# A change to a kernel

A Trainium2 kernel in raw Bass. Each change is traced through the code before it is run; then its result is given, and at the end why.

## The inputs

From the reference program:

~~~python
D_MODEL = 1024
BATCH = 1
SEQ = 512
DEPTH = 1
MEM_LEN = 256
D_MIX = D_MODEL
DN_HEAD_DIM = 128
DN_HEADS = (D_MIX // 2) // DN_HEAD_DIM
D_DN = DN_HEADS * DN_HEAD_DIM
D_RG = D_MIX - D_DN
RG_BLOCKS = 4
RG_BLOCK_W = D_RG // RG_BLOCKS
RG_C = 8.0
CONV_WIDTH = 4
CHUNK = 64
XA_HEADS = 4
XA_HEAD_DIM = D_MODEL // XA_HEADS
N_EXPERTS = 32
TOP_K = 4
D_FF = D_MODEL
SWIGLU_LIMIT = 7.0
SWIGLU_ALPHA = 1.702
MOE_BLOCK = 128
EPS = 1e-6
kernel_name = "hybrid_deltanet_rglru_memxattn_moe"
~~~

The reference program's inputs, by name, type and shape:

~~~text
x: float32 [1, 512, 1024]
mem: float32 [1, 256, 1024]
norm_mix: float32 [1, 1024]
w_in: float32 [1, 1024, 3080]
dn_conv: float32 [1, 4, 1536]
dn_a_log: float32 [1, 4]
dn_dt_bias: float32 [1, 4]
dn_norm: float32 [1, 128]
rg_conv: float32 [1, 4, 512]
rg_conv_b: float32 [1, 512]
rg_w_a: float32 [1, 4, 128, 128]
rg_b_a: float32 [1, 4, 128]
rg_w_x: float32 [1, 4, 128, 128]
rg_b_x: float32 [1, 4, 128]
rg_lambda: float32 [1, 512]
w_out: float32 [1, 1024, 1024]
norm_cross: float32 [1, 1024]
norm_mem: float32 [1, 1024]
w_cq: float32 [1, 1024, 1024]
w_ckv: float32 [1, 1024, 2048]
w_co: float32 [1, 1024, 1024]
norm_moe: float32 [1, 1024]
w_router: float32 [1, 1024, 32]
b_router: float32 [1, 32]
w_gate: float32 [1, 32, 1024, 1024]
b_gate: float32 [1, 32, 1024]
w_up: float32 [1, 32, 1024, 1024]
b_up: float32 [1, 32, 1024]
w_down: float32 [1, 32, 1024, 1024]
b_down: float32 [1, 32, 1024]
norm_final: float32 [1024]
~~~

## The kernel

This version passes the check below. Parts that the changes do not touch are left out, as marked.

~~~python
# ... lines 1 to 3 stand in the diff
ALU = mybir.AluOpType
ACT = mybir.ActivationFunctionType
AX_X = mybir.AxisListType.X
F32 = mybir.dt.float32
BF16 = mybir.dt.bfloat16
F32R = mybir.dt.float32r
I32 = mybir.dt.int32
U32 = mybir.dt.uint32
P = 128
EPS = 1e-6
GELU_C = 0.7978845608028654
def build_layer(nc, x, mem, norm_mix, w_in, dn_conv, dn_a_log, dn_dt_bias, dn_norm, rg_conv, rg_conv_b,
# ... lines 16 to 18 left out
    T, D = x.shape[1], x.shape[2]
    NT = T // P
    KT = D // P
    HALF = KT // 2
    H = dn_a_log.shape[1]
    M = mem.shape[1]
    MT = M // P
    XH = 4
    XD = D // XH
    E = w_router.shape[2]
# ... lines 29 to 46 stand in the diff
        def sem(name):
            return ctx.enter_context(nc.semaphore(name))
        ps = ctx.enter_context(nc.psum_tensor("ps", [P, 8, 512], F32))
        def quarters(bank):
            return ps[:, bank, :].rearrange("p (c f) -> p c f", c=4)
        resid = sb("resid", [P, NT, D])
# ... lines 53 to 56 left out
        ring = sb("ring", [P, 3, KT, D])
        ident = sb("ident", [P, P])
# ... lines 59 to 64 left out
        brt = sb("brt", [P, E])
        small = sb("small", [P, 320])
        ones3 = sb("ones3", [3, P], BF16)
        codes = sb("codes", [1, MAXB], I32)
        experts = sb("experts", [1, MAXB], I32)
# ... lines 70 to 76 stand in the diff
        with ExitStack() as dense:
            act_t = dense.enter_context(nc.sbuf_tensor("act_t", [P, KT, T], F32))
# ... lines 79 to 95 stand in the diff
            at[0] += n
# ... lines 97 to 99 left out
        ss = cols(14)
# ... lines 101 to 126 left out
        tmp = ring[:, 2, :, :].rearrange("p k d -> p (k d)").rearrange("p (a f) -> p a f", f=T)
        a_m, x_m, kdec = tmp[:, 0:4], tmp[:, 4:8], tmp[:, 8:12]
        as_m, q_m = tmp[:, 12:14], tmp[:, 14:16]
        vnew, state = tmp[:, 12, :], tmp[:, 13, :]
# ... lines 131 to 138 stand in the diff
        w_in_slot = [sem(f"w_in_slot{i}") for i in range(6)]
        par_in, ba_in, rgw_in, small_in, bias_in = (sem(n) for n in ("par_in", "ba_in", "rgw_in", "small_in", "bias_in"))
        consts_ready, par_clear = sem("consts_ready"), sem("par_clear")
        par_t, par_ready = sem("par_t"), sem("par_ready")
        xn_ready, tr_done, tr_evac = sem("xn_ready"), sem("tr_done"), sem("tr_evac")
# ... lines 144 to 147 left out
        proj_done, tap_ready, tile_done, sig_ready, silu_done = (sem(n) for n in ("proj_done", "tap_ready", "tile_done", "sig_ready", "silu_done"))
# ... lines 149 to 162 left out
        o_mm, co_mm, h2_ready = sem("o_mm"), sem("co_mm"), sem("h2_ready")
        hn_out = [sem(f"hn_out{i}") for i in range(2)]
# ... lines 165 to 180 stand in the diff
            return [v[h, :, :, c0:c0 + D] for h in range(2)]
        C_BA = 4 * H * P
        FRONT = [front(w_in, 0), front(w_in, D), front(w_in, C_BA + 2 * H),
                 front(w_out, 0), front(w_ckv, 0), front(w_ckv, D), front(w_cq, 0), front(w_co, 0)]
        NF = len(FRONT)
        W_QK, W_VZ, W_RXY, W_OUT, W_CK, W_CV, W_CQ, W_CO = range(NF)
        SLOT = [m % 2 for m in range(NF)]
# ... lines 188 to 223 left out
        A_DN = A_RG + H
        A_H1 = A_DN + NT
# ... lines 226 to 228 left out
        expert_w = [w[0].rearrange("e (h p k) n -> e h p k n", h=2, p=P) for w in (w_gate, w_up, w_down)]
        GM = 2
        base = [16 * SLOT.count(s) for s in range(3)]
        @block.sync
        def _(sp):
# ... lines 234 to 237 left out
            for m in range(NF):
# ... lines 239 to 244 left out
                for h in range(2):
                    s = 2 * SLOT[m] + h
                    sp.dma_start(ring[:, SLOT[m], HALF * h:HALF * (h + 1), :], FRONT[m][h]).then_inc(w_in_slot[s], 16)
                if m == W_QK:
                    sp.dma_start(dtb, dn_dt_bias.to_broadcast([P, H])).then_inc(small_in, 16)
# ... lines 250 to 277 stand in the diff
                e = sp.value_load(experts[0:1, bass.ds(n + 1, 1)], min_val=0, max_val=E - 1)
                for j in range(3):
                    if j == 2:
# ... lines 281 to 295 stand in the diff
                sp.dma_start(ring[:, :, :, :].rearrange("p a k d -> p (a k) d")[:, 4 * t:4 * t + 4, :], y_tok[t]).then_inc(y_in[t], 16)
            for t in range(NT):
                sp.wait_ge(fin_ready, t + 1)
                sp.dma_start(out[0, t * P:(t + 1) * P, :], resid[:, t, :]).then_inc(out_sent, 16)
            sp.wait_ge(out_sent, 16 * NT)
        @block.gpsimd
        def _(pool):
            chain = [0]
            def link(ins):
                chain[0] += 1
                ins.then_inc(pool_c, 1)
                pool.wait_ge(pool_c, chain[0])
# ... lines 308 to 326 left out
            for j in range(22):
                if j + 2 >= F_POOL:
                    pool.wait_ge(wfl_ready, j + 2)
                    pool.wait_ge(wfh_ready, j + 3)
                    pool.tensor_tensor(parts_of(j + 2, 1), piece(j + 2), parts_of(j + 2, 0), ALU.subtract).then_inc(wfl_ready, 1)
                if j < 12:
# ... lines 333 to 339 stand in the diff
                    else:
                        link(pool.tensor_tensor(b_f, b_f, b_part[j // 2], ALU.subtract))
                if j == 4:
                    pool.tensor_copy(b_part[2], b_f).then_inc(bias_split, 1)
# ... lines 344 to 346 left out
            for h in range(H):
                pool.wait_ge(decay_ready, 3 * h + 2)
                pool.affine_select(out=quart(a_m[:, h]), in_=quart(a_m[:, h]), compare_op=ALU.is_ge, fill=0.0,
                                   base=-1, pattern=[[0, 4], [-1, P]], channel_multiplier=1).then_inc(masked_ready, 1)
                pool.affine_select(out=quart(qkt[:, h]), in_=quart(qkt[:, h]), compare_op=ALU.is_ge, fill=0.0,
                                   base=0, pattern=[[0, 4], [1, P]], channel_multiplier=-1).then_inc(masked_ready, 1)
# ... lines 353 to 373 left out
            pool.wait_ge(co_mm, 1)
# ... lines 375 to 385 left out
            link(pool.tensor_scalar(ef[:, 32:64], ef[:, 0:E], float(CAP * P), None, ALU.mult))
            link(pool.tensor_copy(ef[:, 96:99], it_i[:, 96:99]))
# ... lines 388 to 408 stand in the diff
            def take(col, table, at):
                return pool.tensor_tensor(idx[:, col:col + 1], table[:, at], zero_i, ALU.add)
            for c in range(2):
                if c > 0:
                    pool.wait_ge(xgt_done, c)
                link(take(0, tok_tab, slice(CAP * c, CAP * c + 1)))
                gather()
            take(1, row_tab, slice(0, 1)).then_inc(row_ready, 1)
            pool.wait_ge(codes_ready, 1)
            n_blocks = pool.value_load(nblocks[0:1, 0:1], min_val=E, max_val=MAXB - 3)
            with pool.Fori(0, n_blocks) as n:
                code1 = pool.value_load(codes[0:1, bass.ds(n + 1, 1)], min_val=0, max_val=E * CAP)
                code2 = pool.value_load(codes[0:1, bass.ds(n + 2, 1)], min_val=0, max_val=E * CAP)
                pool.wait_ge(xgt_done, n + 2)
                stand(4)
                take(0, tok_tab, bass.ds(code2, 1)).then_inc(stood, 1)
                pool.wait_ge(stood, n + 2)
                stand(1)
                gather()
                pool.wait_ge(y_ready, n * 2 + 2)
                stand(2)
# ... lines 430 to 436 stand in the diff
                take(1, row_tab, bass.ds(code1, 1)).then_inc(row_ready, 1)
        @block.scalar
        def _(act):
            chain = [0]
            def link(ins):
                chain[0] += 1
                ins.then_inc(act_c, 1)
                act.wait_ge(act_c, chain[0])
# ... lines 445 to 458 left out
            def norm_rows(src, s, waits=()):
                for w in waits:
                    act.wait_ge(*w)
                if s >= 2:
                    act.wait_ge(tr_done, 2 * (s - 1))
                link(act.activation(xn[:, s % 2], src, ACT.Square, accum_out=ss[:, s:s + 1]))
                act.activation(rms[:, s:s + 1], ss[:, s:s + 1], ACT.Sqrt, scale=1.0 / D, bias=eps_t).then_inc(stat_ready, 1)
                act.wait_ge(rstd_ready, s + 1)
                act.activation(xn[:, s % 2], src, ACT.Copy, scale=rstd[:, s:s + 1]).then_inc(xn_ready, 1)
            def piece_hi(f):
# ... lines 469 to 474 left out
                act.activation(parts_of(f, 0), piece(f), ACT.Copy).then_inc(wfh_ready, 1)
            def normed_hi(s, src):
                t = (s if s < NT else s - MT) % NT
                act.wait_ge(tr_evac, 2 * (s + 1))
                act.activation(act_hi[:, :, t * P:(t + 1) * P], src[:, :, t * P:(t + 1) * P], ACT.Copy).then_inc(ah_ready, 1)
# ... lines 480 to 486 left out
            piece_hi(0)
# ... lines 488 to 494 stand in the diff
            def tap(j, r, nj, bias):
# ... lines 496 to 498 left out
                if bias is None:
                    act.activation(chan[:, j], ps[:, j % 6], ACT.Copy, scale=w3).then_inc(tap_ready, 1)
                else:
                    act.activation(chan[:, j], ps[:, j % 6], ACT.Identity, scale=w3, bias=bias).then_inc(tap_ready, 1)
            def sigmoid_of(j):
                act.wait_ge(tile_done, j + 1)
                if j >= 2:
                    act.wait_ge(silu_done, j - 1)
                act.activation(extra[:, 4 + j % 2], chan[:, j], ACT.Sigmoid).then_inc(sig_ready, 1)
# ... lines 508 to 513 left out
            for j in range(24):
# ... lines 515 to 522 left out
                if 12 <= j < 16:
                    act.wait_ge(proj_done, j + 1)
                    act.wait_ge(silu_done, min(j - 1, 12))
                    if j - 2 >= 12:
                        act.wait_ge(tile_done, j - 1)
                    act.activation(extra[:, 4 + j % 2], ps[:, j % 6], ACT.Sigmoid).then_inc(sig_ready, 1)
                if j in (11, 14):
                    i = (11, 14).index(j)
                    act.wait_ge(l2_evac, 4 * i + 4)
                    act.activation(chan[:, 16 + 4 * i:20 + 4 * i], chan[:, 16 + 4 * i:20 + 4 * i], ACT.Sqrt, scale=float(P) if i == 0 else 1.0,
# ... lines 533 to 535 left out
                    tap(j, R_RCONV, 4, par[:, R_RCB + j - 16:R_RCB + j - 15])
# ... lines 537 to 543 stand in the diff
                    act.wait_ge(yt_ready, j - 19)
                    act.activation(extra[:, 6 + j % 2], extra[:, 6 + j % 2], ACT.Tanh, scale=GELU_C).then_inc(tanh_ready, 1)
# ... lines 546 to 550 left out
            for n in range(4):
                for g in range(2):
                    act.wait_ge(gate_mm, 2 * n + g + 1)
                    r = (R_BA if g == 0 else R_BX) + n
                    act.activation(act_t[:, 4 * g + n], ps[:, 6 + g], ACT.Sigmoid, bias=par[:, r:r + 1]).then_inc(ri_ready, 1)
# ... lines 556 to 659 left out
            for t in range(NT):
# ... lines 661 to 665 left out
                for h in range(XH):
                    c = 4 * (t % 2) + h
                    act.activation(pr[:, h], scv[:, h], ACT.Exp, scale=XD ** -0.5, bias=nmx[:, c:c + 1],
                                   accum_out=rsum[:, c:c + 1]).then_inc(ex_ready, 1)
# ... lines 670 to 672 left out
            for i in range(8):
                act.wait_ge(o_mm, i + 1)
# ... lines 675 to 683 stand in the diff
                if c in (8, 10):
                    norm_h2(c // 2 - 4)
            norm_h2(2)
            norm_h2(3)
# ... lines 688 to 735 stand in the diff
            pe.wait_ge(consts_ready, 3)
            pe.wait_ge(par_in, 16 * 11)
            pe.transpose(ps[:, 7, 0:P], par_rows[:], ident[:]).then_inc(par_t, 1)
            def transposes(s):
                pe.wait_ge(xn_ready, s + 1)
                for b in range(2):
                    bank = 2 * (s % 2) + 4 + b
# ... lines 743 to 748 left out
                    last.then_inc(tr_done, 1)
# ... lines 750 to 982 left out
            for t in range(NT):
# ... lines 984 to 987 left out
                pe.wait_ge(h2_ready, 5)
# ... lines 989 to 991 left out
            pe.wait_ge(oh_ready, 1)
# ... lines 993 to 995 left out
                pe.matmul(ps[:, 1, u * E:NT * E], ones[:], extra[:, 3, 0:(NT - u) * E], start=False, stop=(u == NT - 1))
# ... lines 997 to 1004 stand in the diff
                last.then_inc(xgt_done, 1)
            for j in range(NT * TOPK):
# ... lines 1007 to 1009 left out
                last = pe.matmul(ps[:, 3, 0:E * CAP], oh_pos[:, j], oh_blk[:, j], start=(j == 0), stop=(j == NT * TOPK - 1))
# ... lines 1011 to 1063 stand in the diff
        def _(dve):
            chain = [0]
            def link(ins):
                chain[0] += 1
                ins.then_inc(dve_c, 1)
                dve.wait_ge(dve_c, chain[0])
# ... lines 1070 to 1074 left out
            def evac_t(s, gain, dst):
                for b in range(2):
                    dve.wait_ge(tr_done, 2 * s + b + 1)
# ... lines 1078 to 1082 left out
            def piece_lo(f):
                dve.wait_ge(wfh_ready, f + 1)
                dve.tensor_tensor(parts_of(f, 1), piece(f), parts_of(f, 0), ALU.subtract).then_inc(wfl_ready, 1)
            def normed_lo(t, count, src):
                dve.wait_ge(ah_ready, count)
                ts = slice(t * P, (t + 1) * P)
                dve.tensor_tensor(act_lo[:, :, ts], src[:, :, ts], act_hi[:, :, ts], ALU.subtract).then_inc(al_ready, 1)
# ... lines 1090 to 1097 left out
            piece_lo(0)
# ... lines 1099 to 1105 stand in the diff
            link(dve.tensor_scalar(sp_in[:, 16:20], par[:, R_LAM:R_LAM + 4], -1.0, None, ALU.mult))
            dve.scalar_tensor_tensor(out=sp_s, in0=sp_in, scalar=-1.0, in1=sp_in, op0=ALU.mult, op1=ALU.max).then_inc(sp_ready, 1)
            dve.wait_ge(exp_small, 1)
            link(dve.tensor_scalar(sp_s, sp_e, 2.0, None, ALU.add))
# ... lines 1110 to 1316 left out
                evac_h2(t)
# ... lines 1318 to 1325 stand in the diff
            topi = extra[:, 5, 64:96].bitcast(U32)
# ... lines 1327 to 1334 left out
            dve.tensor_tensor(gates[:], t4[:, :, 0:4], t4[:, :, 0:1].to_broadcast([P, NT, TOPK]), ALU.subtract).then_inc(top_ready, 1)
            ef = extra[:, 1, :]
            it_i = extra[:, 0, :].bitcast(I32)
            oh = extra[:, 6, :].rearrange("p (t k e) -> p t k e", t=NT, k=TOPK)
# ... lines 1339 to 1344 left out
            for t in range(NT):
                last = dve.tensor_reduce(mask[:, t], oh[:, t].rearrange("p k e -> p e k"), AX_X, ALU.add)
            last.then_inc(oh_ready, 1)
            dve.wait_ge(gexp_ready, 1)
# ... lines 1349 to 1356 stand in the diff
                                   ef[:, 32:64].unsqueeze(1).to_broadcast([P, NT, E]), ALU.add))
            for t in range(NT):
                last = dve.tensor_tensor(oh[:, t], oh[:, t], posp[:, t:t + 1].to_broadcast([P, TOPK, E]), ALU.mult)
# ... lines 1360 to 1383 left out
            dve.tensor_reduce(extra[:, 7, 484:485], rank, AX_X, ALU.add).then_inc(tab_step, 1)
# ... lines 1385 to 1390 left out
            dve.tensor_scalar(tok_tab, row_tab, 2, None, ALU.arith_shift_right).then_inc(tab_step, 1)
            dve.wait_ge(tab_mm, 2)
            dve.wait_ge(iota_ready, 1)
            link(dve.tensor_scalar(extra[0:1, 7, 486:486 + N_MORE], ps[0:1, 4, 0:N_MORE], float(E * CAP), None, ALU.add))
# ... lines 1395 to 1439 stand in the diff
            for t in range(NT + 1):
                if t < NT:
                    dve.wait_ge(y_in[t], 16)
                    for k in range(TOPK):
                        ins = dve.scalar_tensor_tensor(out=resid[:, t], in0=yv[:, 4 * t + k], scalar=gates[:, t, k:k + 1], in1=resid[:, t],
                                                       op0=ALU.mult, op1=ALU.add)
                        ins.then_inc(comb_ready if k == TOPK - 1 else tail_c, 1)
                        if k < TOPK - 1:
                            dve.wait_ge(tail_c, 3 * t + k + 1)
# ... lines 1449 to 1475 left out
~~~

## The check

Each version is built for the chip and then run in the instruction-level simulator with its race detector on. The run must end, and the outputs must be finite and agree with the reference within bounds. A version can fail by a data race, a semaphore race, a deadlock, NaN or inf, wrong values, a read of memory that it has not written, or a refusal by the build. The simulator fills memory that was never written with NaN and refuses most reads of bytes that still belong to an earlier tile.

## Change 1, to the kernel above

~~~diff
--- before.py
+++ after.py
@@ -1,3 +1,4 @@
+import math
 from contextlib import ExitStack
 import concourse.bass as bass
 from concourse import mybir
@@ -29,18 +30,19 @@
     TOPK = 4
     N_ROW = T * TOPK
     CAP = NT
-    NSPLIT = 4
+    NSPLIT = 6
     MAXB = 50
     N_MORE = MAXB - E
     GU = 2 * KT
     N_POOL = 10
-    SPLIT = GU + HALF
+    SPLIT = GU + KT
     NOBODY = 1 << 20
+    CLIP = 7.0 / (1.0 + math.exp(-1.702 * 7.0))
     LEVELS = [1, 2, 4, 8, 16, 32, 64]
     assert D == 1024 and T == 512 and H == 4 and M == 256 and E == 32
     hn_rows = nc.dram_tensor("hn_rows", [T, D], F32, kind="Internal").ap()
     y_rows = nc.dram_tensor("y_rows", [N_ROW, D], F32, kind="Internal").ap()
-    bias_parts = nc.dram_tensor("bias_parts", [E, 3, 3 * D], BF16, kind="Internal").ap()
+    bias_parts = nc.dram_tensor("bias_parts", [E, 3, 2 * D], BF16, kind="Internal").ap()
     with ExitStack() as ctx:
         def sb(name, shape, dt=F32):
             return ctx.enter_context(nc.sbuf_tensor(name, shape, dt))
@@ -70,7 +72,6 @@
         nblocks = sb("nblocks", [1, 2], I32)
         gates = sb("gates", [P, NT, TOPK])
         guard = sb("guard", [1, 8])
-        gain_moe = sb("gain_moe", [P, KT])
         idx = sb("idx", [P, 2], I32)
         xn = sb("xn", [P, 2, D])
         extra = sb("extra", [P, 8, T])
@@ -79,17 +80,26 @@
             chan = dense.enter_context(nc.sbuf_tensor("chan", [P, 24, T], F32))
         with ExitStack() as attention:
             act_hi = attention.enter_context(nc.sbuf_tensor("act_hi", [P, KT, T], F32R))
-        wsp = sb("wsp", [P, NSPLIT, 2, D], F32R)
+        wsp = sb("wsp", [P, 4, 2, D], F32R)
         x_hi, x_lo = sb("x_hi", [P, D], F32R), sb("x_lo", [P, D], F32R)
-        hid_hi, hid_lo = sb("hid_hi", [P, HALF * P], F32R), sb("hid_lo", [P, HALF * P], F32R)
-        hid_t = sb("hid_t", [P, HALF * P])
-        y_sb, xg, gt, up = (sb(n, [P, D]) for n in ("y_sb", "xg", "gt", "up"))
-        row_tab, tok_tab = extra[:, 3, P:P + E * CAP + 1].bitcast(I32), extra[:, 3, 264:264 + E * CAP + 1].bitcast(I32)
-        zero_i = extra[:, 3, 500:501].bitcast(I32)
+        hid_hi, hid_lo = sb("hid_hi", [P, D], F32R), sb("hid_lo", [P, D], F32R)
+        wsp_b = sb("wsp_b", [P, 2, 2, D], F32R)
+        tabs = sb("tabs", [P, 2 * E * CAP + 4], I32)
+        row_tab, tok_tab = tabs[:, 0:E * CAP + 1], tabs[:, E * CAP + 1:2 * E * CAP + 2]
+        zero_i = tabs[:, 2 * E * CAP + 2:2 * E * CAP + 3]
+        def split_w(c, part):
+            i = c % NSPLIT
+            return wsp[:, i, part] if i < 4 else wsp_b[:, 5 - i, part]
+        gain_row = chan[:, 16:18, :].rearrange("p a t -> p (a t)")
+        g_prod, g_all = chan[:, 17, :], extra[:, 7, P:2 * P]
+        g_tr = chan[0:E, 16, :]
+        bd_rows = chan[0:E, 18:20, :]
+        row_buf = [chan[:, a:a + 2, :].rearrange("p a t -> p (a t)") for a in (20, 22)]
         oh_pos = chan[:, 8:12, :].rearrange("p a t -> p (a t)").rearrange("p (j f) -> p j f", f=P)
         oh_blk = chan[:, 12:16, :].rearrange("p a t -> p (a t)").rearrange("p (j f) -> p j f", f=E * CAP)
-        bias3 = extra[0:3, 4:7, :].rearrange("p a t -> p (a t)").bitcast(BF16)
-        sig_e = up
+        flat = lambda a: a.rearrange("p a t -> p (a t)")
+        bias3 = flat(extra[0:3, 4:6, :]).bitcast(BF16)
+        y_sb, up, gs, xg = flat(extra[:, 0:2, :]), flat(extra[:, 2:4, :]), flat(extra[:, 6:8, :]), xn[:, 1]
         hid = up
         at = [0]
         def cols(n):
@@ -131,8 +141,8 @@
         y_m, qkt = extra[:, 0:4], extra[:, 4:8]
         def onrm(h):
             return tmp[:, (14, 15, 12, 13)[h]]
-        b_f = extra[0:3 * E, 0:2, :].rearrange("p a t -> p (a t)")
-        b_part = [extra[0:3 * E, u, :].bitcast(BF16) for u in (2, 3, 6)]
+        b_f = extra[0:2 * E, 0:2, :].rearrange("p a t -> p (a t)")
+        b_part = [extra[0:2 * E, u, :].bitcast(BF16) for u in (2, 3, 6)]
         def quart(ap):
             return ap.rearrange("p (c f) -> p c f", c=4)
         x_in = [sem(f"x_in{t}") for t in range(NT)]
@@ -165,16 +175,17 @@
         lg_mm, top_ready, gexp_ready, oh_ready, pos_mm = (sem(n) for n in ("lg_mm", "top_ready", "gexp_ready", "oh_ready", "pos_mm"))
         codes_ready, ohp_ready, ohb_ready, iota_ready = (sem(n) for n in ("codes_ready", "ohp_ready", "ohb_ready", "iota_ready"))
         bias_split, bias_out = sem("bias_split"), sem("bias_out")
-        xg_clear, xg_in, xgt_done, xt_ready = (sem(n) for n in ("xg_clear", "xg_in", "xgt_done", "xt_ready"))
+        xg_in, xgt_done, gain_in, rows_ready = (sem(n) for n in ("xg_in", "xgt_done", "gain_in", "rows_ready"))
         bias3_in = sem("bias3_in")
         tab_step, tab_mm, row_ready = (sem(n) for n in ("tab_step", "tab_mm", "row_ready"))
         hidhi_ready, hidlo_ready = sem("hidhi_ready"), sem("hidlo_ready")
+        bd_mm, bd_added = sem("bd_mm"), sem("bd_added")
         wfh_ready, wfl_ready, wf_used, ah_ready, al_ready = (sem(n) for n in ("wfh_ready", "wfl_ready", "wf_used", "ah_ready", "al_ready"))
-        gt_ready, sg_ready, hid_ready, hidt_done, hidt_ready = (sem(n) for n in ("gt_ready", "sg_ready", "hid_ready", "hidt_done", "hidt_ready"))
+        sg_ready, hid_ready, hidt_done = (sem(n) for n in ("sg_ready", "hid_ready", "hidt_done"))
         down_done, y_ready, y_out = sem("down_done"), sem("y_ready"), sem("y_out")
         y_in = [sem(f"y_in{t}") for t in range(NT)]
         comb_ready, nf_in, fin_ready, out_sent = sem("comb_ready"), sem("nf_in"), sem("fin_ready"), sem("out_sent")
-        stood, hi_ready, lo_ready, split_used, xhi_ready, xlo_ready, bias3_used, down_half, gs_ready, up_ready, tail_c = (sem(n) for n in ("stood", "hi_ready", "lo_ready", "split_used", "xhi_ready", "xlo_ready", "bias3_used", "down_half", "gs_ready", "up_ready", "tail_c"))
+        stood, hi_ready, lo_ready, split_used, xhi_ready, xlo_ready, bias3_used, up_half, gs_ready, up_ready, tail_c = (sem(n) for n in ("stood", "hi_ready", "lo_ready", "split_used", "xhi_ready", "xlo_ready", "bias3_used", "up_half", "gs_ready", "up_ready", "tail_c"))
         block = ctx.enter_context(nc.Block())
         def front(w, c0):
             v = w[0].rearrange("(h k p) n -> h p k n", h=2, p=P)
@@ -250,28 +261,36 @@
                     sp.dma_start(alog, dn_a_log.to_broadcast([P, H])).then_inc(small_in, 16)
                     sp.dma_start(brt[:], b_router.to_broadcast([P, E])).then_inc(small_in, 16)
                     sp.dma_start(w_rt[:], w_router[0].rearrange("(k p) n -> p k n", p=P)).then_inc(small_in, 16)
-                    sp.dma_start(gain_moe[:].rearrange("p (h k) -> p h k", h=2),
-                                 norm_moe[0].rearrange("(h p k) -> p h k", h=2, p=P)).then_inc(small_in, 16)
-                    for i, b in enumerate((b_gate, b_up, b_down)):
+                    for i, b in enumerate((b_gate, b_up)):
                         sp.dma_start(extra[E * i:E * (i + 1), 0:2, :].rearrange("p a t -> p (a t)"), b[0]).then_inc(bias_in, 16)
                 if m == W_RXY:
                     sp.wait_ge(tr_evac, 2 * NT)
                     sp.dma_start(rgw[:, 0], rg_w_a[0].rearrange("n i o -> i n o")).then_inc(rgw_in, 16)
                     sp.dma_start(rgw[:, 1], rg_w_x[0].rearrange("n i o -> i n o")).then_inc(rgw_in, 16)
                     sp.wait_ge(bias_split, 1)
-                    for i in range(3):
+                    for i in range(2):
                         for part in range(3):
                             sp.dma_start(bias_parts[:, part, i * D:(i + 1) * D], b_part[part][E * i:E * (i + 1)]).then_inc(bias_out, 16)
+            sp.wait_ge(al_ready, A_H1)
+            sp.dma_start(gain_row, norm_moe.to_broadcast([P, D])).then_inc(gain_in, 16)
+            sp.dma_start(bd_rows, b_down[0].rearrange("e (a n) -> e a n", a=2)).then_inc(gain_in, 16)
+            def rows_out(t):
+                sp.wait_ge(rows_ready, t + 1)
+                sp.dma_start(hn_rows[t * P:(t + 1) * P, :], row_buf[t % 2]).then_inc(hn_out[t % 2], 16)
             for j, free in ((1, (wfl_ready, F_CO)), (2, (wfl_ready, F_END)), (0, (co_mm, 8))):
                 sp.wait_ge(*free)
                 for h in range(2):
                     sp.dma_start(ring[:, (GM + j) % 3, HALF * h:HALF * (h + 1), :],
                                  expert_w[j][0, h]).then_inc(w_in_slot[2 * ((GM + j) % 3) + h], 16)
+                if j == 1:
+                    rows_out(0)
+                    rows_out(1)
+            rows_out(2)
+            rows_out(3)
+            sp.wait_ge(tr_done, 2 * (3 * NT + MT))
+            sp.dma_start(xn[:, 0], norm_final.rearrange("(o d) -> o d", o=1).to_broadcast([P, D])).then_inc(nf_in, 16)
             sp.wait_ge(codes_ready, 1)
             sp.dma_start(bias3, bias_parts[0]).then_inc(bias3_in, 16)
-            sp.wait_ge(hn_out[0], 16 * (NT // 2))
-            sp.wait_ge(hn_out[1], 16 * (NT // 2))
-            sp.dma_start(xn[:, 0], norm_final.rearrange("(o d) -> o d", o=1).to_broadcast([P, D])).then_inc(nf_in, 16)
             n_blocks = sp.value_load(nblocks[0:1, 0:1], min_val=E, max_val=MAXB - 3)
             n_more = sp.value_load(nblocks[0:1, 1:2], min_val=E - 1, max_val=MAXB - 4)
             with sp.Fori(0, n_more) as n:
@@ -281,15 +300,13 @@
                         sp.wait_ge(bias3_used, n + 1)
                         sp.dma_start(bias3, bias_parts[bass.ds(e, 1)].rearrange("o a b -> (o a) b")).then_inc(bias3_in, 16)
                     for h in range(2):
-                        if j == 2 and h == 0:
-                            sp.wait_ge(down_half, n + 1)
-                        else:
-                            sp.wait_ge(lo_ready, n * SPLIT + min(KT * j + HALF * (h + 1), SPLIT))
+                        sp.wait_ge(lo_ready, n * SPLIT + (KT * j + HALF * (h + 1)))
                         sp.dma_start(ring[:, (GM + j) % 3, HALF * h:HALF * (h + 1), :],
                                      expert_w[j][bass.ds(e, 1), h].rearrange("o p k n -> (o p) k n"))\
                             .then_inc(w_in_slot[2 * ((GM + j) % 3) + h], 16)
-            sp.wait_ge(lo_ready, n_more * SPLIT + HALF)
-            sp.dma_start(ring[:, GM, 0:HALF, :], expert_w[0][0, 0]).then_inc(w_in_slot[2 * GM], 16)
+            for h in range(2):
+                sp.wait_ge(lo_ready, n_more * SPLIT + HALF * (h + 1))
+                sp.dma_start(ring[:, GM, HALF * h:HALF * (h + 1), :], expert_w[0][0, h]).then_inc(w_in_slot[2 * GM + h], 16)
             sp.wait_ge(y_out, n_blocks * 16)
             y_tok = y_rows.rearrange("(t p k) d -> t p k d", p=P, k=TOPK)
             for t in range(NT):
@@ -333,7 +350,9 @@
                     pool.wait_ge(sig_ready, j + 1)
                     pool.tensor_tensor(chan[:, j], chan[:, j], extra[:, 4 + j % 2], ALU.mult).then_inc(silu_done, 1)
                 if j == 0:
-                    pool.wait_ge(bias_in, 48)
+                    pool.wait_ge(bias_in, 32)
+                    pool.wait_ge(silu_done, 1)
+                    link(pool.tensor_scalar(b_f[E:2 * E], b_f[E:2 * E], 1.0, None, ALU.add))
                 if j < 4:
                     if j % 2 == 0:
                         link(pool.tensor_copy(b_part[j // 2], b_f))
@@ -388,21 +407,27 @@
             link(pool.tensor_copy(ef[:, 128:224], it_i[:, 128:224]))
             link(pool.affine_select(out=extra[:, 2, 0:P], in_=ones[:], compare_op=ALU.is_ge, fill=0.0, base=-1,
                                     pattern=[[1, P]], channel_multiplier=-1))
-            link(pool.memset(extra[:, 3, 500:501], 0.0))
+            link(pool.memset(zero_i, 0))
             pool.iota(codes[0:1, 0:E], pattern=[[CAP, E]], base=0, channel_multiplier=0).then_inc(iota_ready, 1)
-            pool.wait_ge(co_mm, 8)
-            pool.memset(xg[:], 0.0).then_inc(xg_clear, 1)
+            pool.wait_ge(gain_in, 32)
+            for t in range(NT):
+                s = 2 * NT + MT + t
+                pool.wait_ge(xn_ready, s + 1)
+                if t >= 2:
+                    pool.wait_ge(hn_out[t % 2], 16)
+                pool.tensor_tensor(row_buf[t % 2], xn[:, s % 2], gain_row, ALU.mult).then_inc(rows_ready, 1)
             pool.wait_ge(tab_step, 1)
             pos_f = extra[:, 5, 176:192]
             for j in range(N_POOL):
                 pool.tensor_scalar(oh_pos[:, j], ef[:, 288:416], pos_f[:, j:j + 1], None, ALU.is_equal).then_inc(ohp_ready, 1)
-            pool.wait_ge(xg_clear, 1)
+            pool.wait_ge(tr_done, 2 * (3 * NT + MT))
+            pool.wait_ge(rows_ready, NT)
             pool.wait_ge(hn_out[0], 16 * (NT // 2))
             pool.wait_ge(hn_out[1], 16 * (NT // 2))
             def stand(i):
                 return pool.tensor_tensor(guard[:, i:i + 1], guard[:, 0:1], guard[:, 0:1], ALU.mult)
             def gather():
-                pool.indirect_dma_start(out=xg[:], out_offset=None, in_=hn_rows,
+                pool.indirect_dma_start(out=xg, out_offset=None, in_=hn_rows,
                                         in_offset=bass.IndirectOffsetOnAxis(ap=idx[:, 0:1], axis=0),
                                         bounds_check=T - 1, oob_is_err=False).then_inc(xg_in, 16)
             pool.wait_ge(tab_step, 3)
@@ -430,7 +455,7 @@
                 pool.wait_ge(row_ready, n + 1)
                 stand(3)
                 pool.indirect_dma_start(out=y_rows, out_offset=bass.IndirectOffsetOnAxis(ap=idx[:, 1:2], axis=0),
-                                        in_=y_sb[:], in_offset=None, bounds_check=N_ROW - 1,
+                                        in_=y_sb, in_offset=None, bounds_check=N_ROW - 1,
                                         oob_is_err=False).then_inc(y_out, 16)
                 pool.wait_ge(y_out, n * 16 + 16)
                 stand(5)
@@ -488,7 +513,7 @@
             piece_hi(1)
             act.wait_ge(sp_ready, 1)
             act.activation(sp_e, sp_s, ACT.Exp, scale=-1.0).then_inc(exp_small, 1)
-            act.wait_ge(small_in, 16 * 5)
+            act.wait_ge(small_in, 16 * 4)
             act.activation(alog, alog, ACT.Exp).then_inc(exp_small, 1)
             act.wait_ge(sp_ready, 2)
             act.activation(beta, beta, ACT.Sigmoid).then_inc(beta_ready, 1)
@@ -537,7 +562,7 @@
                 if j >= 20:
                     act.wait_ge(proj_done, j + 1)
                     if j == 20:
-                        act.wait_ge(bias_out, 16 * 9)
+                        act.wait_ge(bias_out, 16 * 6)
                     if j >= 22:
                         act.wait_ge(tile_done, j - 1)
                     act.activation(extra[:, 6 + j % 2], ps[:, j % 6], ACT.Square).then_inc(y2_ready, 1)
@@ -675,9 +700,7 @@
                 act.activation(act_hi[:, i], ps[:, 6 + i % 2], ACT.Copy).then_inc(ah_ready, 1)
             def norm_h2(t):
                 s = 2 * NT + MT + t
-                norm_rows(resid[:, t], s, [(h2_ready, (3, 4, 7, 8)[t])] + ([(hn_out[s % 2], 16 * (t // 2))] if t >= 2 else []))
-                act.wait_ge(xn_ready, s + 1)
-                act.dma_start(hn_rows[t * P:(t + 1) * P, :], xn[:, s % 2]).then_inc(hn_out[s % 2], 16)
+                norm_rows(resid[:, t], s, [(h2_ready, (3, 4, 7, 8)[t])] + ([(rows_ready, t - 1)] if t >= 2 else []))
             for c in range(N_CO):
                 if c < N_CO - 2:
                     piece_hi(F_CO + c + 2)
@@ -688,48 +711,62 @@
             act.wait_ge(top_ready, 1)
             act.activation(gates[:], gates[:], ACT.Exp).then_inc(gexp_ready, 1)
             def hi(c, block=None):
-                k = c % KT if c < GU else HALF + c - GU
                 m = (GM + c // KT) % 3
-                s = 2 * m + k // HALF
+                k = c % KT
                 if c % HALF == 0:
-                    act.wait_ge(w_in_slot[s], base[m] + 16 if block is None else block * 16 + (base[m] + 16))
-                if block is not None:
-                    act.wait_ge(split_used, block * SPLIT + (c - NSPLIT + 1))
-                act.activation(wsp[:, c % NSPLIT, 0], ring[:, m, k], ACT.Copy).then_inc(hi_ready, 1)
+                    slot = 2 * m + k // HALF
+                    act.wait_ge(w_in_slot[slot], base[m] + 16 if block is None else block * 16 + (base[m] + 16))
+                act.activation(split_w(c, 0), ring[:, m, k], ACT.Copy).then_inc(hi_ready, 1)
+            def hi_free(c, n):
+                act.wait_ge(split_used, n * SPLIT + (c - NSPLIT + 1))
             act.wait_ge(lg_mm, NT)
-            for c in range(NSPLIT):
+            for c in range(4):
                 hi(c)
+            act.wait_ge(pos_mm, 2)
+            act.wait_ge(rows_ready, NT)
+            act.activation(g_tr, ps[0:E, 5, :], ACT.Copy).then_inc(gexp_ready, 1)
+            act.wait_ge(hn_out[0], 16 * (NT // 2))
+            act.wait_ge(hn_out[1], 16 * (NT // 2))
+            hi(4)
             act.wait_ge(codes_ready, 1)
             n_blocks = act.value_load(nblocks[0:1, 0:1], min_val=E, max_val=MAXB - 3)
-            act.wait_ge(xt_ready, 1)
-            act.activation(x_hi[:], gt[:], ACT.Copy).then_inc(xhi_ready, 1)
+            act.wait_ge(bd_mm, 8)
+            hi(5)
+            xt = ps[:, 6:8, :].rearrange("p b f -> p (b f)")
+            act.wait_ge(xgt_done, 1)
+            act.activation(x_hi[:], xt, ACT.Copy).then_inc(xhi_ready, 1)
             with act.Fori(0, n_blocks) as n:
-                for c in range(NSPLIT, 12):
+                for c in range(NSPLIT, 13):
+                    hi_free(c, n)
                     hi(c, n)
-                act.wait_ge(gt_ready, n + 1)
-                act.activation(sig_e[:], gt[:], ACT.Sigmoid, scale=1.702).then_inc(sg_ready, 1)
-                for c in range(12, SPLIT):
+                act.wait_ge(split_used, n * SPLIT + KT)
+                act.activation(gs, ps[:, 0:2, :].rearrange("p b f -> p (b f)"), ACT.Sigmoid, scale=1.702).then_inc(sg_ready, 1)
+                for c in range(13, 22):
+                    hi_free(c, n)
                     hi(c, n)
-                act.wait_ge(hidt_done, n * 2 + 1)
-                act.activation(hid_t[:], ps[:, 0], ACT.Copy).then_inc(hidt_ready, 1)
-                act.wait_ge(hidt_done, n * 2 + 2)
-                act.activation(hid_hi[:], ps[:, 1], ACT.Copy).then_inc(hidhi_ready, 1)
-                act.wait_ge(xt_ready, n + 2)
-                act.activation(x_hi[:], gt[:], ACT.Copy).then_inc(xhi_ready, 1)
+                for i in range(2):
+                    act.wait_ge(hidt_done, n * 2 + (i + 1))
+                    act.activation(hid_hi[:, i * 512:(i + 1) * 512], ps[:, i], ACT.Copy).then_inc(hidhi_ready, 1)
+                act.wait_ge(xgt_done, n + 2)
+                act.activation(x_hi[:], xt, ACT.Copy).then_inc(xhi_ready, 1)
+                for c in range(22, SPLIT):
+                    hi_free(c, n)
+                    hi(c, n)
                 for c in range(NSPLIT):
-                    if c == 0:
-                        act.wait_ge(w_in_slot[2 * GM], n * 16 + (base[GM] + 32))
-                    act.wait_ge(split_used, n * SPLIT + (SPLIT + c - NSPLIT + 1))
-                    act.activation(wsp[:, c, 0], ring[:, GM, c], ACT.Copy).then_inc(hi_ready, 1)
-                act.wait_ge(row_ready, n + 1)
-                for i in range(2):
-                    act.wait_ge(*((down_done, n + 1) if i == 0 else (split_used, n * SPLIT + SPLIT)))
-                    act.activation(y_sb[:, i * 512:(i + 1) * 512], ps[:, 4 + i], ACT.Copy).then_inc(y_ready, 1)
+                    if c == NSPLIT - 1:
+                        act.wait_ge(row_ready, n + 1)
+                        for i in range(2):
+                            act.wait_ge(*((down_done, n + 1) if i == 0 else (split_used, n * SPLIT + SPLIT)))
+                            act.activation(y_sb[:, i * 512:(i + 1) * 512], ps[:, 4 + i], ACT.Copy).then_inc(y_ready, 1)
+                    hi_free(SPLIT + c, n)
+                    if c % HALF == 0:
+                        act.wait_ge(w_in_slot[2 * GM + c // HALF], n * 16 + (base[GM] + 32))
+                    act.activation(split_w(c, 0), ring[:, GM, c], ACT.Copy).then_inc(hi_ready, 1)
             for t in range(NT):
                 act.wait_ge(comb_ready, t + 1)
                 if t >= 1:
                     act.wait_ge(stat_ready, 14 + t)
-                link(act.activation(xn[:, 1], resid[:, t], ACT.Square, accum_out=ss[:, t:t + 1]))
+                link(act.activation(up, resid[:, t], ACT.Square, accum_out=ss[:, t:t + 1]))
                 act.activation(rms[:, t:t + 1], ss[:, t:t + 1], ACT.Sqrt, scale=1.0 / D, bias=eps_t).then_inc(stat_ready, 1)
         @block.tensor
         def _(pe):
@@ -997,8 +1034,12 @@
             for t in range(NT):
                 last = pe.matmul(ps[:, 2, 0:E], ones[:], mask[:, t], start=(t == 0), stop=(t == NT - 1))
             last.then_inc(pos_mm, 1)
+            pe.wait_ge(oh_ready, 2)
+            for t in range(NT):
+                last = pe.transpose(ps[0:E, 5, t * P:(t + 1) * P], g_all[:, t * E:(t + 1) * E], ident[:])
+            last.then_inc(pos_mm, 1)
             def gathered_transposes():
-                xgk = xg[:].rearrange("t (h p k) -> t h k p", h=2, k=HALF)
+                xgk = xg.rearrange("t (h p k) -> t h k p", h=2, k=HALF)
                 for b in range(2):
                     for k in range(4):
                         last = pe.transpose(quarters(6 + b)[:, k], xgk[:, b, k], ident[:])
@@ -1011,53 +1052,70 @@
             last.then_inc(tab_mm, 1)
             pe.wait_ge(tab_step, 2)
             pe.matmul(ps[0:1, 4, 0:N_MORE], extra[:, 7, 484:485], ident[:, 0:N_MORE], start=True, stop=True).then_inc(tab_mm, 1)
+            pe.wait_ge(gexp_ready, 2)
+            pe.wait_ge(gain_in, 32)
+            for g in range(8):
+                if g >= 4:
+                    pe.wait_ge(bd_added, g - 3)
+                pe.matmul(ps[:, (0, 1, 2, 5)[g % 4]], g_tr[:, (g // 2) * P:(g // 2 + 1) * P], bd_rows[:, g % 2],
+                          start=True, stop=True).then_inc(bd_mm, 1)
             pe.wait_ge(xg_in, 16)
             gathered_transposes()
             pe.wait_ge(codes_ready, 1)
             n_blocks = pe.value_load(nblocks[0:1, 0:1], min_val=E, max_val=MAXB - 3)
-            d0, d1 = 2 * ((GM + 2) % 3), 2 * ((GM + 2) % 3) + 1
+            pe.wait_ge(bd_added, 8)
             with pe.Fori(0, n_blocks) as n:
+                def tile(bank, c, i, a, last_k):
+                    for part, (w, xp) in enumerate(((0, a[0]), (1, a[0]), (0, a[1]))):
+                        o = pe.matmul(ps[:, bank + i], xp[:, c % KT * P:(c % KT + 1) * P], split_w(c, w)[:, i * 512:(i + 1) * 512],
+                                      start=False, stop=(last_k and part == 2))
+                    return o
+                x_parts = (x_hi, x_lo)
                 pe.wait_ge(bias3_in, n * 16 + 16)
-                pe.wait_ge(xlo_ready, n + 1)
                 for j in range(2):
                     for i in range(2):
-                        pe.matmul(ps[:, 2 * j + i], ones3[:], bias3[:, j * D + i * 512:j * D + (i + 1) * 512], start=True, stop=False)
-                    for k in range(KT):
+                        last = pe.matmul(ps[:, 2 * j + i], ones3[:], bias3[:, j * D + i * 512:j * D + (i + 1) * 512], start=True, stop=False)
+                    if j == 0:
+                        pe.wait_ge(xlo_ready, n + 1)
+                    else:
+                        last.then_inc(bias3_used, 1)
+                    for k in range(KT if j == 0 else KT - 2):
                         c = KT * j + k
                         pe.wait_ge(lo_ready, n * SPLIT + (c + 1))
-                        ks = slice(k * P, (k + 1) * P)
                         for xp, part in ((x_hi, 0), (x_hi, 1), (x_lo, 0)):
                             for i in range(2):
-                                last = pe.matmul(ps[:, 2 * j + i], xp[:, ks], wsp[:, c % NSPLIT, part, i * 512:(i + 1) * 512],
+                                last = pe.matmul(ps[:, 2 * j + i], xp[:, k * P:(k + 1) * P], split_w(c, part)[:, i * 512:(i + 1) * 512],
                                                  start=False, stop=(k == KT - 1 and xp is x_lo))
                         last.then_inc(split_used, 1)
+                for i in range(2):
+                    for c in (GU - 2, GU - 1):
+                        if i == 0:
+                            pe.wait_ge(lo_ready, n * SPLIT + (c + 1))
+                        last = tile(2, c, i, x_parts, c == GU - 1)
+                        if i == 1:
+                            last.then_inc(split_used, 1)
+                    if i == 0:
+                        last.then_inc(up_half, 1)
                 pe.wait_ge(xg_in, n * 16 + 32)
                 gathered_transposes()
-                for i in range(2):
-                    last = pe.matmul(ps[:, 4 + i], ones3[:], bias3[:, 2 * D + i * 512:2 * D + (i + 1) * 512], start=True, stop=False)
-                last.then_inc(bias3_used, 1)
-                hk = hid[:].rearrange("t (h p k) -> t h k p", h=2, k=HALF)
+                hk = hid.rearrange("t (h p k) -> t h k p", h=2, k=HALF)
                 for b in range(2):
                     pe.wait_ge(hid_ready, n * 2 + (b + 1))
                     for k in range(4):
                         last = pe.transpose(quarters(b)[:, k], hk[:, b, k], ident[:])
                     last.then_inc(hidt_done, 1)
-                pe.wait_ge(w_in_slot[d0], n * 16 + (base[d0 // 2] + 16))
-                pe.wait_ge(hidt_ready, n + 1)
-                for k in range(HALF):
-                    for i in range(2):
-                        last = pe.matmul(ps[:, 4 + i], hid_t[:, k * P:(k + 1) * P],
-                                         ring[:, d0 // 2, k, i * 512:(i + 1) * 512], start=False, stop=False)
-                last.then_inc(down_half, 1)
-                pe.wait_ge(hidlo_ready, n + 1)
-                for k in range(HALF):
+                for k in range(KT):
                     c = GU + k
                     pe.wait_ge(lo_ready, n * SPLIT + (c + 1))
+                    if k % HALF == 0:
+                        pe.wait_ge(hidhi_ready, n * 2 + (k // HALF + 1))
                     for xp, part in ((hid_hi, 0), (hid_hi, 1), (hid_lo, 0)):
+                        if xp is hid_lo and k % HALF == 0:
+                            pe.wait_ge(hidlo_ready, n * 2 + (k // HALF + 1))
                         for i in range(2):
-                            last = pe.matmul(ps[:, 4 + i], xp[:, k * P:(k + 1) * P], wsp[:, c % NSPLIT, part, i * 512:(i + 1) * 512],
-                                             start=False, stop=(k == HALF - 1 and xp is hid_lo))
-                            if k == HALF - 1 and xp is hid_lo and i == 0:
+                            last = pe.matmul(ps[:, 4 + i], xp[:, k * P:(k + 1) * P], split_w(c, part)[:, i * 512:(i + 1) * 512],
+                                             start=(k == 0 and xp is hid_hi and part == 0), stop=(k == KT - 1 and xp is hid_lo))
+                            if k == KT - 1 and xp is hid_lo and i == 0:
                                 last.then_inc(down_done, 1)
                     last.then_inc(split_used, 1)
         @block.vector
@@ -1099,7 +1157,7 @@
             piece_lo(1)
             bt = ps[:, 7, 0:32].rearrange("p (c w) -> p w c", c=4)
             dve.wait_ge(ba_done, 1)
-            dve.wait_ge(small_in, 16 * 5)
+            dve.wait_ge(small_in, 16 * 4)
             v3 = lambda a: a.rearrange("p (h c) -> p h c", h=4)
             dve.tensor_copy(v3(beta), bt[:, 0:4])
             dve.tensor_tensor(v3(sp_in[:, 0:16]), bt[:, 4:8], dtb.unsqueeze(2).to_broadcast([P, 4, 4]), ALU.add)
@@ -1318,8 +1376,7 @@
             s += NT
             def lo(c, count):
                 dve.wait_ge(hi_ready, count)
-                k = c % KT if c < GU else HALF + c - GU
-                dve.tensor_tensor(wsp[:, c % NSPLIT, 1], ring[:, (GM + c // KT) % 3, k], wsp[:, c % NSPLIT, 0], ALU.subtract).then_inc(lo_ready, 1)
+                dve.tensor_tensor(split_w(c, 1), ring[:, (GM + c // KT) % 3, c % KT], split_w(c, 0), ALU.subtract).then_inc(lo_ready, 1)
             dve.wait_ge(iota_ready, 1)
             lg = extra[:, 4, 0:NT * E].rearrange("p (t e) -> p t e", t=NT)
             top = extra[:, 5, 0:64]
@@ -1349,8 +1406,14 @@
             link(dve.tensor_reduce(top[:, 40:44], gates[:], AX_X, ALU.add))
             link(dve.reciprocal(top[:, 40:44], top[:, 40:44]))
             link(dve.tensor_tensor(gates[:], gates[:], top[:, 40:44].unsqueeze(2).to_broadcast([P, NT, TOPK]), ALU.mult))
-            for c in range(2):
-                lo(c, c + 1)
+            dve.wait_ge(rows_ready, NT)
+            gp4 = g_prod.rearrange("p (t k e) -> p t k e", t=NT, k=TOPK)
+            for t in range(NT):
+                last = dve.tensor_tensor(gp4[:, t], oh[:, t], gates[:, t].unsqueeze(2).to_broadcast([P, TOPK, E]), ALU.mult)
+            link(last)
+            for t in range(NT):
+                last = dve.tensor_reduce(g_all[:, t * E:(t + 1) * E], gp4[:, t].rearrange("p k e -> p e k"), AX_X, ALU.add)
+            last.then_inc(oh_ready, 1)
             dve.wait_ge(pos_mm, 1)
             posp = extra[:, 7, 0:NT * E].rearrange("p (t e) -> p t e", t=NT)
             link(dve.tensor_tensor(posp, ps[:, 1, 0:NT * E].rearrange("p (t e) -> p t e", t=NT),
@@ -1395,45 +1458,48 @@
             link(dve.tensor_copy(codes[0:1, E:MAXB], extra[0:1, 7, 486:486 + N_MORE]))
             link(dve.tensor_scalar(experts[:], codes[:], 2, None, ALU.arith_shift_right))
             dve.tensor_scalar(experts[:], experts[:], E - 1, None, ALU.min).then_inc(codes_ready, 1)
-            for c in range(2, NSPLIT):
+            def add_bias(g):
+                dve.wait_ge(bd_mm, g + 1)
+                r = resid[:, g // 2, (g % 2) * 512:(g % 2 + 1) * 512]
+                dve.tensor_tensor(r, r, ps[:, (0, 1, 2, 5)[g % 4]], ALU.add).then_inc(bd_added, 1)
+            for c in range(4):
                 lo(c, c + 1)
+                add_bias(2 * c)
+                add_bias(2 * c + 1)
+            lo(4, 5)
+            lo(5, 6)
             dve.wait_ge(codes_ready, 1)
             n_blocks = dve.value_load(nblocks[0:1, 0:1], min_val=E, max_val=MAXB - 3)
-            def evac_xt():
-                for b in range(2):
-                    g = gain_moe[:, 4 * b:4 * b + 4].unsqueeze(2).to_broadcast([P, 4, P])
-                    last = dve.tensor_tensor(quart(gt[:, 512 * b:512 * (b + 1)]), quarters(6 + b), g, ALU.mult)
-                return last
-            dve.wait_ge(xgt_done, 1)
-            evac_xt().then_inc(xt_ready, 1)
+            xt = ps[:, 6:8, :].rearrange("p b f -> p (b f)")
             dve.wait_ge(xhi_ready, 1)
-            dve.tensor_tensor(x_lo[:], gt[:], x_hi[:], ALU.subtract).then_inc(xlo_ready, 1)
+            dve.tensor_tensor(x_lo[:], xt, x_hi[:], ALU.subtract).then_inc(xlo_ready, 1)
             with dve.Fori(0, n_blocks) as n:
-                for c in range(NSPLIT, 11):
+                for c in range(NSPLIT, 13):
                     lo(c, n * SPLIT + (c + 1))
-                dve.wait_ge(split_used, n * SPLIT + KT)
-                dve.tensor_scalar(gt[:], ps[:, 0:2, :].rearrange("p b f -> p (b f)"), 7.0, None, ALU.min).then_inc(gt_ready, 1)
-                lo(11, n * SPLIT + 12)
                 dve.wait_ge(sg_ready, n + 1)
-                dve.tensor_tensor(gt[:], gt[:], sig_e[:], ALU.mult).then_inc(gs_ready, 1)
-                for c in range(12, GU + 1):
+                dve.tensor_tensor(gs, ps[:, 0:2, :].rearrange("p b f -> p (b f)"), gs, ALU.mult).then_inc(gs_ready, 1)
+                for c in range(13, 19):
                     lo(c, n * SPLIT + (c + 1))
-                dve.wait_ge(split_used, n * SPLIT + GU)
-                dve.wait_ge(gs_ready, n + 1)
                 for i in range(2):
                     hs = slice(i * 512, (i + 1) * 512)
-                    dve.tensor_scalar(up[:, hs], ps[:, 2 + i], 7.0, -7.0, ALU.min, ALU.max).then_inc(up_ready, 1)
+                    if i == 0:
+                        dve.wait_ge(up_half, n + 1)
+                        dve.wait_ge(gs_ready, n + 1)
+                    else:
+                        dve.wait_ge(split_used, n * SPLIT + GU)
+                    dve.tensor_scalar(up[:, hs], ps[:, 2 + i], 8.0, -6.0, ALU.min, ALU.max).then_inc(up_ready, 1)
                     dve.wait_ge(up_ready, n * 2 + (i + 1))
-                    dve.scalar_tensor_tensor(out=hid[:, hs], in0=up[:, hs], scalar=1.0, in1=gt[:, hs], op0=ALU.add, op1=ALU.mult).then_inc(hid_ready, 1)
-                for c in (GU + 1, GU + 2):
+                    dve.scalar_tensor_tensor(out=hid[:, hs], in0=gs[:, hs], scalar=CLIP, in1=up[:, hs], op0=ALU.min, op1=ALU.mult).then_inc(hid_ready, 1)
+                lo(19, n * SPLIT + 20)
+                for i in range(2):
+                    dve.wait_ge(hidhi_ready, n * 2 + (i + 1))
+                    dve.tensor_tensor(hid_lo[:, i * 512:(i + 1) * 512], ps[:, i], hid_hi[:, i * 512:(i + 1) * 512], ALU.subtract).then_inc(hidlo_ready, 1)
+                lo(20, n * SPLIT + 21)
+                lo(21, n * SPLIT + 22)
+                dve.wait_ge(xhi_ready, n + 2)
+                dve.tensor_tensor(x_lo[:], xt, x_hi[:], ALU.subtract).then_inc(xlo_ready, 1)
+                for c in range(22, SPLIT):
                     lo(c, n * SPLIT + (c + 1))
-                dve.wait_ge(hidhi_ready, n + 1)
-                dve.tensor_tensor(hid_lo[:], ps[:, 1], hid_hi[:], ALU.subtract).then_inc(hidlo_ready, 1)
-                lo(GU + 3, n * SPLIT + SPLIT)
-                dve.wait_ge(xgt_done, n + 2)
-                evac_xt().then_inc(xt_ready, 1)
-                dve.wait_ge(xhi_ready, n + 2)
-                dve.tensor_tensor(x_lo[:], gt[:], x_hi[:], ALU.subtract).then_inc(xlo_ready, 1)
                 for c in range(NSPLIT):
                     lo(c, n * SPLIT + (SPLIT + c + 1))
             yv = ring[:, :, :, :].rearrange("p a k d -> p (a k) d")
~~~

### Trace

**1. Hunks in order.**
- Constants: NSPLIT 6, SPLIT 24, CLIP, and `bias_parts` narrowed to 2·D. `gain_moe` goes.
- Buffers: `wsp` keeps 4 slots and `wsp_b` adds 2. `hid_hi` and `hid_lo` become full width, and `tabs` is new. Gain, gate-product, bias and row buffers are views of `chan`. `y_sb`, `up`, `gs` are views of `extra`, and `xg` is `xn[:, 1]`.
- Sync: gain and b_down loads, `rows_out`, `norm_final` moved, and whole-slot expert reloads.
- GpSimd: +1 on b_up, row products, new gather waits.
- Scalar: `hi`, `g_tr`, `x_hi` read from PSUM, new loop order.
- Tensor: gate transposes in bank 5, b_down matmuls in banks 0, 1, 2, 5, fully split down projection.
- Vector: g_all, `add_bias`, new clip.

**2. Which bytes share an address?** `dense` closes before `wsp` is allocated. From the common base, `act_t` is 0–16 KiB and `chan[j]` starts at 16+2j KiB. `wsp` takes 0–32, `x_hi/x_lo` 32–40 (chan 8–11), `hid_hi/hid_lo` 40–48 (chan 12–15), and `wsp_b` 48–64 (chan 16–23). `tabs` (1040 B) lies past `chan`. The old set ended at 62 KiB under chan's 64, so the peak grows by 1040−32 = 1008 B. The full total cannot be formed because allocations are left out.

**3. Slots 4 and 5.** `split_w(4)` is `wsp_b[:, 1]`, chan 20–23, which is `row_buf`. ACT waits for both `hn_out` at 32 before `hi(4)`, so the stores have finished reading. `split_w(5)` is chan 16–19: `g_tr`, `g_prod`, `bd_rows`. `act.wait_ge(bd_mm, 8)` precedes `hi(5)`. Both are held back by completion counts.

**4. Are chan 16–19 idle when `gain_row` and `bd_rows` land?** The DMA waits `al_ready >= A_H1`, with `A_H1 = A_DN + NT`, which looks like the cumulative count after the h1 splits. What attention keeps in chan is left out. The old kernel cleared `xg` (about chan 17–18) only after `co_mm` 8. No printed line shows a clash, and this remains open.

**5. h2 rows.** s = 10+t. Norm t=2 reuses slot 0 and waits `rows_ready` 1 as well as `tr_done` 22. Norm t=3 waits 2. GpSimd waits `hn_out[t % 2]` 16 before refilling row buffer 2 or 3. Sync issues stores 0 and 1 before waiting on `F_END`, so no cycle forms. Store 2 cannot start before GpSimd has passed its wait of 16, because it needs `rows_ready` 3, so the shared semaphore is unambiguous.

**6. xn reuse.** `norm_final` goes to `xn[:, 0]` after `rows_out(3)` (`rows_ready` 4) and `tr_done` 28 = 2·14. Gathers into `xn[:, 1]` wait for the same two counts and both `hn_out`. Does losing the memset expose NaN on skipped rows? Slot 1 holds the finite normalized rows of s=13, and skipped rows are dropped again on the scatter by `bounds_check`.

**7. Bias path.** `small_in` now has dtb, alog, brt and w_rt: 4·16 matches. `bias_in` has 2 DMAs (32). `bias_out` has 2·3 = 6 (96). `b_f[E:2E]` starts at partition 32 and is incremented and linked before the first `tensor_copy`. bias3 is 1024 words, or 2048 bf16 = 2·D.

**8. Gate and b_down path.** `g_prod` overwrites part of `gain_row` only after `rows_ready` 4, and `oh` is still one-hot because the `posp` product comes later. Bank 5's h2 transposes were evacuated before `oh_ready` 2. ACT copies `g_tr` at `pos_mm` 2: one increment comes after the bank 2 sums and one after these transposes. bd matmul g ≥ 4 waits `bd_added` g−3, exactly the add from g−4. Banks 1 and 2 are read before `tab_step` 2. g=7 ends with `bd_mm` 8, and PE waits `bd_added` 8 before the loop. A cycle with `hi(5)`? DVE needs only hi 0–3 for its eight adds, and ACT reaches them first. None.

**9. Do the loop counts hold?** Since 24 % 6 = 0, chunk c keeps its slot in every block. `hi_free(6, 0)` wants 1, chunk 0's use; `hi_free(21)` wants 16; prefetch chunk 5 wants 24n+24. Block 0's initial six chunks give `lo_ready` 6, and DVE continues at 7. Reloads of GM wait lo 24n+4 and 24n+8, and ACT's prefetch waits 16n+32 at c=0 and c=4. At c=8, ring 0 waits 64+16+16n. The last trip's prefetch is fed by the two loads after the Sync loop. `y_tok` later fills only rings 0 and 1 (16 rows), so lagging prefetch reads of ring 2 do not meet it.

**10. Could a block deadlock?** ACT does hi 6–12 (`hi_free(12)` = 7), sigmoid at split 8, hi 13–21 (at most 16), then hidden halves. DVE does lo 12, gs, lo 13–18, `up_half`, split 16, lo 19, hid_lo. PE needs lo 16 for up, then hid. The down half k=4 needs hidlo 2 and lo 21, and DVE produces them in that order. Every wait points backward, and a middle trip only adds 24n.

**11. PSUM reuse.** Gate banks 0 and 1 are read by ACT, then by DVE after `sg_ready`, and PE overwrites them after `hid_ready`. `up_half` follows the last bank 2 matmul, so DVE reads bank 2 while PE writes bank 3. The next block's bias into 0 and 1 comes after PE waited hidhi and hidlo 2n+2. Banks 6 and 7 are rewritten only after `xlo_ready` n+1, which follows ACT's read as well. The down group starts on 4 and 5 after the next `hidhi_ready`, which ACT gives after its `y_sb` copies. This satisfies the Trainium skill's PSUM page, which wants engines separated by bank and quadrant.

**12. SBUF reuse.** `x_hi` is rewritten at `xgt_done` n+2, behind gate and up in PE order; the TensorE page states that matmuls start and complete in program order. `gs` waits on the next block's split count, past `hid_ready`. `y_sb` waits `row_ready` n+1, given after GpSimd's `y_out` wait. bias3 is reloaded after `bias3_used`. ACT's final square uses `up`, leaving `xn[:, 1]` to the unconsumed last gather.

**13. Values.** g·sigmoid(1.702g) exceeds CLIP exactly when g > 7, so the minimum agrees with clipping first. up+1 clipped to [−6, 8] agrees too. The gain is now in the rows. b_down enters through normalized gates. The hid layout `(h p k)` matches bank b and k = 4b+j. `hid_lo` and `x_lo` each have a single PSUM input.

**14. Moved tables.** `row_tab`, `tok_tab` and `zero_i` live in fresh `tabs`; `zero_i` gets `memset(zero_i, 0)`. The fill of row_tab's last column is left out. g_all at `extra[:, 7, 128:256]` could meet scratch such as `rank`, whose place is not printed.

**15. Weighing.** No printed line yields a fault. The riskiest new access is the overlay of `wsp_b` on the bias and row buffers, closed by `act.wait_ge(bd_mm, 8)` and the `hn_out` waits. What remains is the early load into chan 16–19, 1008 B of space and unseen scratch. The version is expected to pass.

Verdict before the run: it passes the check (chance of passing: 77 in 100).

### Result

The version passed the check. It also gave the right result on a Trainium2 chip.

## Why change 1 passed

A near version failed with a data race:

~~~text
RaceCondition: Serialization hazard (Pool instruction with Q7 core 2 reading SBUF partitions 32-47 then Pool instruction with Q7 core 0 reading SBUF partitions 32-47): the earlier instruction is Pool instruction #33 and engine Pool is only synchronized with Pool instructions through #32 when the current instruction issues; two Q7 cores both reading, or both writing, the same 16 SBUF partitions at the same time can corrupt data and hang the Pool engine (seen on trn2 hardware). Make the Pool engine wait for the earlier instruction's completion before it issues the current one.
Earlier instruction:
[cut]
~~~

From that version to this one:

~~~diff
--- before.py
+++ after.py
@@ -352,4 +352,5 @@
                 if j == 0:
                     pool.wait_ge(bias_in, 32)
+                    pool.wait_ge(silu_done, 1)
                     link(pool.tensor_scalar(b_f[E:2 * E], b_f[E:2 * E], 1.0, None, ALU.add))
                 if j < 4:
~~~

The change adds a Pool instruction that works on a slice starting at partition 32: `link(pool.tensor_scalar(b_f[E:2 * E], b_f[E:2 * E], 1.0, None, ALU.add))`, with E = 32. Just before it in trip j = 0 stands `pool.tensor_tensor(chan[:, j], chan[:, j], extra[:, 4 + j % 2], ALU.mult).then_inc(silu_done, 1)`, which starts at partition 0 and is not linked.

In a Pool compute instruction the Q7 cores are counted from the operand's start partition. Core 2 therefore reads partitions 32-47 in the multiply, and core 0 reads the same partitions in the add. Issue order does not hold core 0 back until core 2 is done, as the Trainium skill's GPSIMD page says of consecutive Pool instructions.

The near version lacks only `pool.wait_ge(silu_done, 1)`. Its message names core 2, then core 0, both on partitions 32-47, with Pool synchronized only through #32 while the earlier instruction is #33. The message as shown gives no operands, but the one added line waits for this multiply's increment and removes the fault, which fits #33 being the multiply. In the passing version the wait needs the multiply's own completion increment. On the other side, `link` completes the add before `pool.tensor_copy(b_part[j // 2], b_f)` starts again at partition 0. The deciding rule comes from the message.

The trace in hindsight. The forecast was right. Step 7 came nearest: it noted that `b_f[E:2E]` "starts at partition 32" and that the add is "linked before the first `tensor_copy`". That closes only the later side; the multiply in front and `pool.wait_ge(silu_done, 1)` were never tested, and step 15 ranked the `wsp_b` overlay as riskiest instead. No step is stated falsely. Steps 4 and 14 rested on left-out lines, as did step 8 for the read of bank 2 and the evacuation of bank 5. The pass settles the space doubt of step 2, and the checker found no clash in chan 16–19 or the `extra` scratch; the right result on the chip agrees but does not prove every schedule.

To carry over. When a change adds a Pool compute instruction whose operand starts at a nonzero partition, map the Q7 cores from each operand's start and check for a completion wait against the Pool instructions on both sides, even when they touch different buffers.
